# Loading the expert gate/up weights two chunks per DMA: row order inside a pair, landing semaphores, ring slots of the last half item, and the matching transposes of the tokens

A Trainium2 kernel in raw Bass, reviewed for correctness before it was run.

## The reference

~~~python
import math
import jax, jax.numpy as jnp
from jax import lax
import numpy as np
D_MODEL = 1024
BATCH = 1
SEQ = 512
DEPTH = 1
CHUNK = 64
Q_BLOCK = 128
D_CONV = D_MODEL // 2
CONV_WIDTH = 31
N_DIFF_HEADS = 4
DIFF_HEAD_DIM = 64
VALUE_HEAD_DIM = 2 * DIFF_HEAD_DIM
D_ATTN = N_DIFF_HEADS * VALUE_HEAD_DIM
D_IN = 2 * D_CONV + 3 * D_ATTN
REL_BUCKETS = 32
REL_MAX_DIST = 128
N_EXPERTS = 32
TOP_K = 4
D_FF = D_MODEL
SWIGLU_LIMIT = 7.0
SWIGLU_ALPHA = 1.702
MOE_BLOCK = 128
EPS = 1e-5
kernel_name = "hybrid_conv_diffattn_moe_block"
def rms_norm(x, g):
    xf = x.astype(jnp.float32)
    y = xf * lax.rsqrt(jnp.mean(xf * xf, axis=-1, keepdims=True) + EPS)
    return (y * g.astype(jnp.float32)).astype(x.dtype)
def layer_norm(x, g, b):
    xf = x.astype(jnp.float32)
    mu = jnp.mean(xf, axis=-1, keepdims=True)
    xc = xf - mu
    y = xc * lax.rsqrt(jnp.mean(xc * xc, axis=-1, keepdims=True) + EPS)
    return (y * g.astype(jnp.float32) + b.astype(jnp.float32)).astype(x.dtype)
def t5_bucket(rel):
    nb = REL_BUCKETS // 2
    max_exact = nb // 2
    ret = jnp.where(rel > 0, nb, 0)
    n = jnp.abs(rel)
    nf = jnp.maximum(n, 1).astype(jnp.float32)
    large = max_exact + (jnp.log(nf / max_exact) / math.log(REL_MAX_DIST / max_exact)
                         * (nb - max_exact)).astype(jnp.int32)
    large = jnp.minimum(large, nb - 1)
    return ret + jnp.where(n < max_exact, n, large)
def conv_mixer(a, g, conv_w, conv_b, ln_g, ln_b):
    u = a * jax.nn.sigmoid(g)
    kern = conv_w[:, None, :].astype(u.dtype)
    y = lax.conv_general_dilated(u, kern, window_strides=(1,),
                                 padding=[(CONV_WIDTH - 1, 0)],
                                 dimension_numbers=('NWC', 'WIO', 'NWC'),
                                 feature_group_count=D_CONV)
    y = layer_norm(y + conv_b, ln_g, ln_b)
    return jax.nn.silu(y)
def diff_attention(q, k, v, q_g, k_g, lam_qk, subln_g, rel_bias, lambda_init):
    B, S = q.shape[0], q.shape[1]
    q = rms_norm(q, q_g).transpose(0, 2, 3, 1, 4)
    k = rms_norm(k, k_g).transpose(0, 2, 3, 1, 4)
    v = v.transpose(0, 2, 1, 3)
    lf = lam_qk.astype(jnp.float32)
    lam = jnp.exp(jnp.sum(lf[0] * lf[1])) - jnp.exp(jnp.sum(lf[2] * lf[3])) + lambda_init
    scale = DIFF_HEAD_DIM ** -0.5
    table = rel_bias.astype(jnp.float32)
    outs = []
    for qb in range(S // Q_BLOCK):
        q0 = qb * Q_BLOCK
        end = q0 + Q_BLOCK
        qi = q[:, :, :, q0:end]
        kj = k[:, :, :, :end]
        vj = v[:, :, :end]
        s = jnp.einsum('bhmqd,bhmkd->bhmqk', qi, kj).astype(jnp.float32) * scale
        qpos = jnp.arange(q0, end, dtype=jnp.int32)[:, None]
        kpos = jnp.arange(end, dtype=jnp.int32)[None, :]
        bias = table[t5_bucket(kpos - qpos)].transpose(2, 0, 1)
        s = s + bias[None, :, None]
        allowed = (kpos // CHUNK) <= (qpos // CHUNK)
        s = jnp.where(allowed, s, -jnp.inf)
        p = jax.nn.softmax(s, axis=-1)
        pd = p[:, :, 0] - lam * p[:, :, 1]
        outs.append(jnp.einsum('bhqk,bhkv->bhqv', pd.astype(v.dtype), vj))
    o = jnp.concatenate(outs, axis=2)
    o = rms_norm(o, subln_g) * (1.0 - lambda_init)
    return o.transpose(0, 2, 1, 3).reshape(B, S, D_ATTN)
def moe_ffn(h, router_w, router_b, w_gate_up, b_gate_up, w_down, b_down):
    B, S, D = h.shape
    N = B * S
    xt = h.reshape(N, D)
    logits = (xt @ router_w).astype(jnp.float32) + router_b.astype(jnp.float32)
    top_vals, top_idx = lax.top_k(logits, TOP_K)
    gates = jax.nn.softmax(top_vals, axis=-1)
    NK = N * TOP_K
    e_flat = top_idx.reshape(-1)
    t_flat = jnp.arange(NK, dtype=jnp.int32) // TOP_K
    g_flat = gates.reshape(-1)
    order = jnp.argsort(e_flat)
    e_sorted = e_flat[order]
    counts = jnp.bincount(e_flat, length=N_EXPERTS)
    padded = (counts + MOE_BLOCK - 1) // MOE_BLOCK * MOE_BLOCK
    pad_end = jnp.cumsum(padded)
    pad_start = pad_end - padded
    start = jnp.cumsum(counts) - counts
    rank = jnp.arange(NK, dtype=jnp.int32) - start[e_sorted]
    dest = pad_start[e_sorted] + rank
    n_blocks = -(-NK // MOE_BLOCK) + N_EXPERTS
    L = n_blocks * MOE_BLOCK
    buf_tok = jnp.full((L,), N, dtype=jnp.int32).at[dest].set(t_flat[order])
    buf_gate = jnp.zeros((L,), jnp.float32).at[dest].set(g_flat[order])
    block_start = jnp.arange(n_blocks, dtype=jnp.int32) * MOE_BLOCK
    block_expert = jnp.minimum(jnp.searchsorted(pad_end, block_start, side='right'), N_EXPERTS - 1)
    x_pad = jnp.concatenate([xt, jnp.zeros((1, D), xt.dtype)], axis=0)
    xb = x_pad[buf_tok].reshape(n_blocks, MOE_BLOCK, D)
    def expert_block(args):
        xblk, e = args
        gu = xblk @ w_gate_up[e] + b_gate_up[e]
        gate = jnp.minimum(gu[:, 0::2], SWIGLU_LIMIT)
        lin = jnp.clip(gu[:, 1::2], -SWIGLU_LIMIT, SWIGLU_LIMIT)
        act = gate * jax.nn.sigmoid(SWIGLU_ALPHA * gate) * (lin + 1.0)
        return act @ w_down[e] + b_down[e]
    yb = lax.map(expert_block, (xb, block_expert)).reshape(L, D)
    y = jnp.zeros((N + 1, D), jnp.float32).at[buf_tok].add(yb.astype(jnp.float32) * buf_gate[:, None])
    return y[:N].astype(h.dtype).reshape(B, S, D)
def setup_inputs(seed: int = 0) -> dict:
    key = jax.random.key(seed)
    ks = jax.random.split(key, 21)
    f32 = jnp.float32
    def nrm(k, shape, scale):
        return jax.random.normal(k, shape, f32) * scale
    return {
        "x": nrm(ks[0], (BATCH, SEQ, D_MODEL), 1.0),
        "norm_mix_g": 1.0 + nrm(ks[1], (DEPTH, D_MODEL), 0.02),
        "w_in": nrm(ks[2], (DEPTH, D_MODEL, D_IN), D_MODEL ** -0.5),
        "conv_w": nrm(ks[3], (DEPTH, CONV_WIDTH, D_CONV), CONV_WIDTH ** -0.5),
        "conv_b": nrm(ks[4], (DEPTH, D_CONV), 0.01),
        "conv_ln_g": 1.0 + nrm(ks[5], (DEPTH, D_CONV), 0.02),
        "conv_ln_b": nrm(ks[6], (DEPTH, D_CONV), 0.01),
        "q_norm_g": 1.0 + nrm(ks[7], (DEPTH, 2, DIFF_HEAD_DIM), 0.02),
        "k_norm_g": 1.0 + nrm(ks[8], (DEPTH, 2, DIFF_HEAD_DIM), 0.02),
        "lambda_qk": nrm(ks[9], (DEPTH, 4, DIFF_HEAD_DIM), 0.1),
        "subln_g": 1.0 + nrm(ks[10], (DEPTH, VALUE_HEAD_DIM), 0.02),
        "rel_bias": nrm(ks[11], (REL_BUCKETS, N_DIFF_HEADS), 0.5),
        "w_out": nrm(ks[12], (DEPTH, D_CONV + D_ATTN, D_MODEL), (D_CONV + D_ATTN) ** -0.5),
        "norm_ffn_g": 1.0 + nrm(ks[13], (DEPTH, D_MODEL), 0.02),
        "router_w": nrm(ks[14], (DEPTH, D_MODEL, N_EXPERTS), D_MODEL ** -0.5),
        "router_b": nrm(ks[15], (DEPTH, N_EXPERTS), 0.01),
        "w_gate_up": nrm(ks[16], (DEPTH, N_EXPERTS, D_MODEL, 2 * D_FF), D_MODEL ** -0.5),
        "b_gate_up": nrm(ks[17], (DEPTH, N_EXPERTS, 2 * D_FF), 0.01),
        "w_down": nrm(ks[18], (DEPTH, N_EXPERTS, D_FF, D_MODEL), D_FF ** -0.5),
        "b_down": nrm(ks[19], (DEPTH, N_EXPERTS, D_MODEL), 0.01),
    }
def reference(x, norm_mix_g, w_in, conv_w, conv_b, conv_ln_g, conv_ln_b, q_norm_g, k_norm_g,
              lambda_qk, subln_g, rel_bias, w_out, norm_ffn_g, router_w, router_b,
              w_gate_up, b_gate_up, w_down, b_down):
    B, S, _ = x.shape
    h = x
    for layer in range(DEPTH):
        lambda_init = 0.8 - 0.6 * math.exp(-0.3 * layer)
        u = rms_norm(h, norm_mix_g[layer])
        proj = u @ w_in[layer]
        a, g, q, k, v = jnp.split(
            proj, [D_CONV, 2 * D_CONV, 2 * D_CONV + D_ATTN, 2 * D_CONV + 2 * D_ATTN], axis=-1)
        conv_out = conv_mixer(a, g, conv_w[layer], conv_b[layer], conv_ln_g[layer], conv_ln_b[layer])
        q = q.reshape(B, S, N_DIFF_HEADS, 2, DIFF_HEAD_DIM)
        k = k.reshape(B, S, N_DIFF_HEADS, 2, DIFF_HEAD_DIM)
        v = v.reshape(B, S, N_DIFF_HEADS, VALUE_HEAD_DIM)
        attn_out = diff_attention(q, k, v, q_norm_g[layer], k_norm_g[layer], lambda_qk[layer],
                                  subln_g[layer], rel_bias, lambda_init)
        mixed = jnp.concatenate([conv_out, attn_out], axis=-1)
        h = h + mixed @ w_out[layer]
        hn = rms_norm(h, norm_ffn_g[layer])
        h = h + moe_ffn(hn, router_w[layer], router_b[layer], w_gate_up[layer], b_gate_up[layer],
                        w_down[layer], b_down[layer])
    return h
_drawn_inputs = setup_inputs
def setup_inputs(seed=0):
    import zlib
    import numpy as np
    out = dict(_drawn_inputs(seed))
    spreads = {}
    factors = {'conv_b': 3.393, 'conv_ln_b': 3.882, 'router_b': 3.047, 'b_gate_up': 8.0, 'b_down': 8.0}
    for name, (base, spread) in spreads.items():
        noise = np.random.default_rng([zlib.crc32(name.encode()), seed]).standard_normal(out[name].shape)
        drawn = base * np.exp(spread * noise) if base else spread * noise
        out[name] = __import__('jax').numpy.asarray(drawn.astype(out[name].dtype))
    for name, factor in factors.items():
        out[name] = (out[name] * factor).astype(out[name].dtype)
    return out
~~~

## The kernel before

This version passed the check below.

Parts that the change does not touch are left out, as marked.

~~~python
import math
from contextlib import ExitStack
import concourse.bass as bass
from concourse import mybir
F32 = mybir.dt.float32
F32R = mybir.dt.float32r
I32 = mybir.dt.int32
U32 = mybir.dt.uint32
ALU = mybir.AluOpType
ACT = mybir.ActivationFunctionType
AX = mybir.AxisListType
P = 128
S, D = 512, 1024
T, KT = S // P, D // P
DC = 512
TAPS = 31
H, DH, DV = 4, 64, 128
BUCKETS, CHUNK = 32, 64
E, TOPK, FF = 32, 4, 1024
LIMIT, ALPHA = 7.0, 1.702
SILU_LIMIT = ALPHA * LIMIT / (1.0 + math.exp(-ALPHA * LIMIT))
EPS = 1e-5
LAMBDA_INIT = 0.8 - 0.6 * math.exp(-0.3 * 0)
SCALE = DH ** -0.5
MASKED = -1e30
STATIC = 3
HALF_SLOTS = 64
HALVES_N = 15
FULLS_N = E - STATIC - HALVES_N
OVER = 20
FULL_COLS = E + OVER + 4
HALF_COLS = HALVES_N + OVER + 5
FULL_AT, HALF_AT = STATIC + HALVES_N - 1, STATIC - 1
NOWHERE = 1 << 20
REL = S + P
CW = 2048
RING, FRONT_RING, HI = 12, 6, 3
N_FRONT = 14
AHEAD = 3
PER_ITEM = 12
UP, DOWN = 8, 4
PE_TAPS, FIRST_TAPS = 24, 16
# ... lines 43 to 58 left out
def build(nc, x, norm_mix_g, w_in, conv_w, conv_b, conv_ln_g, conv_ln_b, q_norm_g, k_norm_g,
# ... lines 60 to 62 left out
    with ctx:
# ... lines 64 to 66 left out
        def sem(name):
            return ctx.enter_context(nc.semaphore(name))
# ... lines 69 to 110 left out
        FULL_OUT, FULL_IN, HALF_IN, HALF_OUT = 2, 3, 4, 5
# ... lines 112 to 129 left out
        PAD = TAPS - 1
# ... lines 131 to 196 left out
        psum = ctx.enter_context(nc.psum_tensor("psum", [P, 8 * 512], F32))
        def bank(i, n=1):
            return psum[:, i * 512:(i + n) * 512]
        bias_rows = nc.dram_tensor("bias_rows", [H, P * REL], F32).ap()
        hn_rows = nc.dram_tensor("hn_rows", [S, D], F32).ap()
# ... lines 202 to 265 left out
        W_OUT = [(0, 0), (1, 0), (0, 1), (1, 1)]
        ROW_BANK, U_BANK, CW_BANK = (4, 5, 6, 7), (0, 1, 4, 5), 7
        IN_PART = {4: (2, 0), 5: (2, 1), 6: (3, 0), 7: (3, 1), 8: (4, 0), 9: (4, 1)}
        V_BANK, QK_BANK = (5, 6, 7, 7), (0, 4)
        TURN_AFTER = {(5, 2): (0, 0), (5, 3): (0, 1), (6, 0): (0, 2), (6, 1): (0, 3), (7, 2): (1, 0), (7, 3): (1, 1)}
        TURN_BANK, VALUE_BANK, SPARE_BANK = 4, 5, 7
        ALONE = 13
# ... lines 273 to 279 left out
        DVE_TAPS = len(dve_taps)
        CONV_END, MEAN, CENTRE, SQUARE, VARIANCE, DEVIATION, NORM, SILU, SPLIT, FIRST_TILE = 3, 4, 4, 4, 5, 5, 6, 6, 7, 8
        TAPS_BESIDE = 8
        HALVES = (slice(0, S // 2), slice(S // 2, S))
        BESIDE_TILES = H * T - FIRST_TILE
        CONV_BANK = [SPARE_BANK] * BESIDE_TILES
        PE_TAPS_BESIDE = (0, 8, 8, 8)
        VALUES_BESIDE = {0: 1, 6: 2, 7: 3}
        LOGITS, RANKS, GROUPS = (2, 3, 2, 4), (2, 3, 3, 5), P // E
        units = [(qb, h) for qb in range(T) for h in range(H)]
        FRONT_SLOT = [0, 1, 2, 3, 4, 5, 0, 1, 2, 3, 0, 1, 2, 3]
        FRONT_USES = [FRONT_SLOT.count(s) for s in range(RING)]
        def slot(number):
            return (number + FRONT_RING) % RING
        def loads(body, number):
            return (body + number // PER_ITEM + FRONT_USES[slot(number)] + 1) * 16
        def chunk(body, number):
            return body * PER_ITEM + number + N_FRONT
        def hi_of(number):
            return (number + N_FRONT) % HI
        def full(p):
            return 2 * p + 2 if isinstance(p, int) else p * 2 + 2
        def half(p):
            return 2 * p + 1 if isinstance(p, int) else p * 2 + 1
        def up_chunk(item, k):
            return chunk(item - 1, UP + k)
        def down_chunk(item, j):
            return chunk(item, 2 * UP + j)
        def full_chunk(p, n):
            return p * PER_ITEM + 38 + n
        FIRST_HI = HI
        consts_total, small_total = [0], [0]
        block = ctx.enter_context(nc.Block())
        @block.sync
        def _(sp):
            for t in range(T):
                sp.dma_start(h1[:, t, :], x[t * P:(t + 1) * P, :]).then_inc(x_loaded[t], 16)
            for c in range(N_FRONT):
# ... lines 318 to 325 left out
                if c < 4:
                    first = (c % 2) * DC + (c // 2) * 256
                    src, parts = w_in[:, first:first + 256], KT
                    if c == 0:
                        sp.dma_start(ring[:, 0, 0:CW // 2].rearrange("p (k n) -> p k n", k=4),
                                     src[0:512, :].rearrange("(k p) n -> p k n", p=P)).then_inc(half_loaded, 16)
                        sp.dma_start(ring[:, 0, CW // 2:CW].rearrange("p (k n) -> p k n", k=4),
                                     src[512:1024, :].rearrange("(k p) n -> p k n", p=P)).then_inc(slot_loaded[0], 16)
                        continue
                elif c < 10:
                    g, kh = IN_PART[c]
                    src, parts = w_in[kh * 512:(kh + 1) * 512, g * DC:(g + 1) * DC], 4
                else:
                    n, kh = W_OUT[c - 10]
                    src, parts = w_out[kh * 512:(kh + 1) * 512, n * 512:(n + 1) * 512], 4
                sp.dma_start(ring[:, FRONT_SLOT[c], :].rearrange("p (k n) -> p k n", k=parts),
                             src.rearrange("(k p) n -> p k n", p=P)).then_inc(slot_loaded[FRONT_SLOT[c]], 16)
            def load_up(number, expert, k):
                sp.dma_start(ring[:, slot(number), :], w_gate_up[expert, k * P:(k + 1) * P, :]
                             ).then_inc(slot_loaded[slot(number)], 16)
            def load_down(number, expert, j):
                src = w_down[expert, j * 2 * P:(j + 1) * 2 * P, :].rearrange("(p k) n -> p (k n)", p=P)
                sp.dma_start(ring[:, slot(number), :], src).then_inc(slot_loaded[slot(number)], 16)
            def load_first(m):
                if m < 2 * UP:
                    load_up(m, m // UP, m % UP)
                else:
                    load_down(m, 0, m - 2 * UP)
            sp.wait_ge(chunk_used, 11)
# ... lines 355 to 371 left out
            for m in range(8, 2 * UP + DOWN):
                if m == PER_ITEM - 3:
                    sp.wait_ge(hn_stored, 16 * T)
                if m == PER_ITEM - 2:
                    sp.wait_ge(bhl_ready, 2)
                if m == PER_ITEM - 1:
                    sp.wait_ge(bhl_moved, 16)
                if m >= PER_ITEM:
                    sp.wait_ge(chunk_used, chunk(0, m) - PER_ITEM + 1)
                elif m >= FRONT_RING:
                    last = max(c for c in range(N_FRONT) if FRONT_SLOT[c] == slot(m))
                    sp.wait_ge(chunk_used, last + 1)
                load_first(m)
            def up_of(item, expert):
                for k in range(UP):
                    sp.wait_ge(chunk_used, up_chunk(item, k) - PER_ITEM + 1)
                    sp.dma_start(ring[:, slot(UP + k), :],
                                 w_gate_up[bass.ds(expert, 1), k * P:(k + 1) * P, :]
                                 .rearrange("a p n -> (a p) n")).then_inc(slot_loaded[slot(UP + k)], 16)
            def down_of(item, expert, first=2 * UP):
                for j in range(DOWN):
                    n = first + j
                    sp.wait_ge(chunk_used, chunk(item, n) - PER_ITEM + 1)
                    sp.dma_start(ring[:, slot(n), :],
                                 w_down[bass.ds(expert, 1), j * 2 * P:(j + 1) * 2 * P, :]
                                 .rearrange("a (p k) n -> (a p) (k n)", p=P)).then_inc(slot_loaded[slot(n)], 16)
            def expert_at(table_i, index):
                return sp.value_load(table_i[0:1, bass.ds(index, 1)], min_val=0, max_val=E - 1)
            for k in range(UP):
                sp.wait_ge(chunk_used, up_chunk(2, k) - PER_ITEM + 1)
                load_up(UP + k, 2, k)
            for j in range(DOWN):
                sp.wait_ge(chunk_used, down_chunk(1, j) - PER_ITEM + 1)
                load_down(2 * UP + j, 1, j)
            sp.wait_ge(items_ready, 1)
            last = sp.value_load(last_pair_i[0:1, 0:1], min_val=HALVES_N, max_val=HALVES_N + OVER)
            up_of(half(1), expert_at(half_e_i, 1))
            for j in range(DOWN):
                sp.wait_ge(chunk_used, down_chunk(2, j) - PER_ITEM + 1)
                load_down(2 * UP + j, 2, j)
            with sp.Fori(1, last) as p:
                e_full = expert_at(full_e_i, p + FULL_AT)
                e_half = expert_at(half_e_i, p)
                e_next = expert_at(half_e_i, p + 1)
                up_of(full(p), e_full)
                down_of(half(p), e_half)
                up_of(half(p) + 2, e_next)
                down_of(full(p), e_full)
            down_of(half(last), expert_at(half_e_i, last), UP)
        @block.gpsimd
        def _(pool):
            n = 0
            def const(ins):
                nonlocal n
                n += 1
                ins.then_inc(consts, 1)
                pool.wait_ge(consts, n)
            const(nc.gpsimd.memset(ident[:, :], 0.0))
            const(nc.gpsimd.memset(tri[:, :], 1.0))
            const(nc.gpsimd.affine_select(out=ident[:, :], in_=ident[:, :], compare_op=ALU.not_equal,
                                          fill=1.0, base=0, pattern=[[-1, P]], channel_multiplier=1))
            const(nc.gpsimd.affine_select(out=tri[:, :], in_=tri[:, :], compare_op=ALU.is_gt,
# ... lines 434 to 509 left out
            pool.wait_ge(sel0_ready, T * (AHEAD - 1))
            nc.gpsimd.memset(xg[:, :], 0.0).then_inc(xg_cleared, 1)
            pool.wait_ge(slot0_ready, 1)
            gather(1, slot0_i[:, 1:2])
# ... lines 514 to 523 left out
            COPY = nc.gpsimd.tensor_copy
            TOKEN, GATE = slice(0, 1), slice(1, 2)
            def landed(n):
                pool.wait_ge(y_scattered, (n + 1) * 16)
                pool.sem_inc(y_free, 1)
            def scatter_full(n, place):
                pool.wait_ge(y_ready, n + 1)
                pool.sem_inc(pool_passed, 1)
# ... lines 532 to 544 left out
            def gather_half(p):
                pool.wait_ge(listed, 2 if isinstance(p, int) else p * 2 + 2)
                if not isinstance(p, int):
                    pool.wait_ge(xg_halfT_done, p - 1)
# ... lines 549 to 553 left out
            def move_half(p):
# ... lines 555 to 557 left out
                COPY(slots[:, HALF_OUT, GATE].bitcast(F32), slots[:, HALF_IN, GATE].bitcast(F32)).then_inc(list_moved, 1)
                pool.wait_ge(list_moved, 2 if isinstance(p, int) else p * 4 - 2)
                pool.sem_inc(gates_ready, 1)
            def move_full(p):
# ... lines 562 to 596 left out
        def _(act):
# ... lines 598 to 608 left out
            def hi_front(c):
                act.wait_ge(slot_loaded[FRONT_SLOT[c]], 16 * FRONT_SLOT[:c + 1].count(FRONT_SLOT[c]))
                if c >= HI:
                    act.wait_ge(chunk_used, c - HI + 1)
                nc.scalar.activation(whi[:, c % HI, :], ring[:, FRONT_SLOT[c], :], ACT.Copy).then_inc(hi_ready, 1)
            def turned_hi(first, last):
                for k in range(first, last):
                    act.wait_ge(xT_done, k + 1)
                    nc.scalar.activation(uT_hi[:, k, :], bank(k), ACT.Copy, scale=gmix[:, k:k + 1]).then_inc(uhi_done, 1)
            act.wait_ge(half_loaded, 16)
            nc.scalar.activation(whi[:, 0, 0:CW // 2], ring[:, 0, 0:CW // 2], ACT.Copy).then_inc(half_hi, 1)
            act.wait_ge(gmix_loaded, 16)
            turned_hi(0, 3)
            act.wait_ge(slot_loaded[0], 16)
            nc.scalar.activation(whi[:, 0, CW // 2:CW], ring[:, 0, CW // 2:CW], ACT.Copy).then_inc(hi_ready, 1)
            turned_hi(3, KT)
            hi_front(1)
# ... lines 626 to 642 left out
            hi_front(4)
            def diagonals(first, last):
                act.wait_ge(cw_ready, 1)
                act.wait_ge(chunk_used, 6 if last <= FIRST_TAPS else 8)
# ... lines 647 to 713 left out
            def o_out(i):
# ... lines 715 to 720 left out
                nc.scalar.activation(o, o, ACT.Square, scale=inv_sum[:, i:i + 1],
                                     accum_out=so[:, i:i + 1]).then_inc(o_evac, 1)
            def o_root(first, end):
                of = slice(first * H, end * H)
                act.wait_ge(o_evac, 2 * H * end)
# ... lines 726 to 780 left out
            def root(t):
                act.wait_ge(h1_done, t + 1)
                nc.scalar.activation(hn[:, t, :], h1[:, t, :], ACT.Square, accum_out=ss2[:, t:t + 1]).then_inc(act_step, 1)
                act.wait_ge(act_step, T + t + 1)
                nc.scalar.activation(rstd2[:, t:t + 1], ss2[:, t:t + 1], ACT.Sqrt, bias=eps, scale=1.0 / D).then_inc(ss2_done, 1)
# ... lines 786 to 794 left out
                nc.scalar.activation(lgT[:, :], bank(LOGITS[t])[:, 0:P], ACT.Copy).then_inc(lgT_evac, 1)
            def store(t):
                act.wait_ge(hn_ready, t + 1)
                act.dma_start(hn_rows[t * P:(t + 1) * P, :], hn[:, t, :]).then_inc(hn_stored, 16)
            def gates_exp(t):
                act.wait_ge(top_ready, t + 1)
                nc.scalar.activation(gates[:, t, 0:4], top8[:, t, 0:4], ACT.Exp, bias=gates[:, t, 4:5],
                                     accum_out=gates[:, t, 5:6]).then_inc(gate_exp, 1)
            def hi_item(body, number):
                act.wait_ge(slot_loaded[slot(number)], loads(body, number))
                act.wait_ge(chunk_used, chunk(body, number) - HI + 1)
                nc.scalar.activation(whi[:, hi_of(number), :], ring[:, slot(number), :], ACT.Copy).then_inc(hi_ready, 1)
            hi_item(0, 0)
            act.wait_ge(scores_done, len(units))
            bias_high()
            o_high(T - 1)
            root(0)
            turned(0)
            root(1)
# ... lines 814 to 841 left out
            def aT_out(n, high=aT_hi):
                for half in range(2):
                    act.wait_ge(aT_done, n * 2 + half + 1)
                    nc.scalar.activation(high[:, half * 4:half * 4 + 4, :], bank(6 + half), ACT.Copy,
                                         scale=1.0 / ALPHA).then_inc(aT_hi_done, 1)
            def y_out(n, place=FULL_OUT):
                act.wait_ge(chunk_used, down_chunk(n, DOWN - 1) + 1)
                act.wait_ge(gates_ready, n + 1)
                act.wait_ge(y_free, n + 1)
                nc.scalar.activation(y_sb[:, :], bank(4, 2), ACT.Copy,
                                     scale=slots[:, place, 1:2].bitcast(F32)).then_inc(y_ready, 1)
            def y_half_out(n, source=4, end=2 * UP + DOWN):
                act.wait_ge(chunk_used, chunk(n, end))
                act.wait_ge(gates_ready, n + 1)
                act.wait_ge(y_free, n)
                nc.scalar.activation(y_half[:, :], bank(source), ACT.Copy,
                                     scale=slots[:, HALF_OUT, 1:2].bitcast(F32)).then_inc(y_ready, 1)
            def high_of(place, where, arrived, passed):
                act.wait_ge(slot_loaded[where], arrived)
                act.wait_ge(chunk_used, passed)
                nc.scalar.activation(whi[:, place, :], ring[:, where, :], ACT.Copy).then_inc(hi_ready, 1)
            def hi_up(p, k):
                before = up_chunk(full(p), k - HI) if k >= HI else down_chunk(full(p) - 2, k + 1)
                high_of((38 + k) % HI, slot(UP + k), loads(full(p) - 1, UP + k), before + 1)
            def hi_down(p, j):
                if j == HI:
                    before = down_chunk(full(p), 0)
                elif isinstance(p, int) and p == 0:
                    before = down_chunk(1, j + 1)
                else:
                    before = up_chunk(full(p), UP - HI + j)
                high_of((46 + j) % HI, slot(2 * UP + j), loads(full(p), 2 * UP + j), before + 1)
            def silu_full(item):
                act.wait_ge(up_done, item + 1)
                if not (isinstance(item, int) and item == 0):
                    act.wait_ge(act_ready, item)
                for part in range(2):
                    cols = slice(part * 512, (part + 1) * 512)
                    nc.scalar.activation(sig[:, cols], bank(2 * part, 2).rearrange("p (f two) -> p two f", two=2)[:, 0, :],
                                         ACT.Silu, scale=ALPHA).then_inc(sig_ready, 1)
            def silu_half(item):
                act.wait_ge(up_done, item + 1)
                act.wait_ge(act_ready, item)
                nc.scalar.activation(sig[:, 0:512], bank(0, 2).rearrange("p (f two) -> p two f", two=2)[:, 0, :],
                                     ACT.Silu, scale=ALPHA).then_inc(sig_half_ready, 1)
            def aT_half_out(p):
# ... lines 888 to 956 left out
        def _(dve):
# ... lines 958 to 963 left out
            TT = nc.vector.tensor_tensor
            TS = nc.vector.tensor_scalar
            STT = nc.vector.scalar_tensor_tensor
            COPY = nc.vector.tensor_copy
# ... lines 968 to 973 left out
            def lo_front(c):
                dve.wait_ge(hi_ready, c + 1)
                TT(wlo[:, FRONT_SLOT[c], :], ring[:, FRONT_SLOT[c], :], whi[:, c % HI, :].bitcast(F32),
                   ALU.subtract).then_inc(lo_ready, 1)
            def turned_lo(first, last):
                for k in range(first, last):
                    dve.wait_ge(uhi_done, k + 1)
                    STT(out=uT_lo[:, k, :], in0=bank(k), scalar=gmix[:, k:k + 1], in1=uT_hi[:, k, :].bitcast(F32),
                        op0=ALU.mult, op1=ALU.subtract).then_inc(u_ready, 1)
            dve.wait_ge(half_hi, 1)
            TT(wlo[:, 0, 0:CW // 2], ring[:, 0, 0:CW // 2], whi[:, 0, 0:CW // 2].bitcast(F32), ALU.subtract).then_inc(half_lo, 1)
            turned_lo(0, 3)
            dve.wait_ge(hi_ready, 1)
            TT(wlo[:, 0, CW // 2:CW], ring[:, 0, CW // 2:CW], whi[:, 0, CW // 2:CW].bitcast(F32), ALU.subtract).then_inc(lo_ready, 1)
            turned_lo(3, KT)
            lo_front(1)
# ... lines 990 to 1159 left out
            for i in range(len(units)):
# ... lines 1161 to 1167 left out
                if i in beside:
                    beside[i]()
            def o_norm(first, end):
                of = slice(first * H, end * H)
                dve.wait_ge(o_std, 1 if end < T else 2)
# ... lines 1173 to 1217 left out
            def position(t):
# ... lines 1219 to 1221 left out
                link(STT(out=pos[:, t, :], in0=bank(RANKS[t])[:, 0:E], scalar=1.0, in1=mask[:, t, 0, :], op0=ALU.add, op1=ALU.mult))
                TS(sel_rows[:, t, :], place[:, :], pos[:, t, 0:1], None, ALU.is_equal).then_inc(rows_chosen, 1)
            def dense_gates():
                dve.wait_ge(gate_exp, T)
# ... lines 1226 to 1245 left out
            def add_down_bias(t):
                dve.wait_ge(bias_dn_done, t + 1)
                TT(h1[:, t, :], bank(4, 2), h1[:, t, :], ALU.add).then_inc(bias_dn_added, 1)
            def lo_item(body, number):
                dve.wait_ge(hi_ready, chunk(body, number) + 1)
                TT(wlo[:, slot(number), :], ring[:, slot(number), :], whi[:, hi_of(number), :].bitcast(F32),
                   ALU.subtract).then_inc(lo_ready, 1)
# ... lines 1253 to 1289 left out
            def order():
                nc.vector.memset(full_e[:, E + OVER:FULL_COLS], 0.0).then_inc(tables_ready, 1)
                nc.vector.memset(half_e[:, HALVES_N + 1:HALF_COLS], 0.0).then_inc(tables_ready, 1)
                nc.vector.memset(half_e_i[0:1, HALVES_N + 1:HALF_COLS], 0).then_inc(tables_ready, 1)
                nc.vector.memset(half_off[:, HALVES_N + 1:HALF_COLS], float(NOWHERE)).then_inc(tables_ready, 1)
                nc.vector.memset(half_off[:, 0:HALVES_N + 1], 0.0).then_inc(tables_ready, 1)
# ... lines 1296 to 1311 left out
                COPY(table[:, 72:73], flag).then_inc(tables_ready, 1)
                TS(table[:, 0:E], iota_e[0:96, :], rank, first, ALU.is_equal, ALU.mult).then_inc(tables_ready, 1)
                TT(f96[0:96, 5:6], flag, limit, ALU.mult).then_inc(tables_ready, 1)
            def places():
# ... lines 1316 to 1321 left out
            def items():
# ... lines 1323 to 1326 left out
                COPY(half_e[:, 0:HALVES_N + 1], halves).then_inc(tables_ready, 1)
                COPY(half_e_i[0:1, 0:HALVES_N + 1], halves[0:1, :]).then_inc(tables_ready, 1)
                COPY(full_off[:, E:E + OVER], bank(5)[:, 192:192 + OVER]).then_inc(tables_ready, 1)
                TS(last_pair_i[0:1, 0:1], bank(5)[0:1, 192 + OVER:193 + OVER], float(HALVES_N), None, ALU.add).then_inc(tables_ready, 1)
                dve.wait_ge(tables_ready, 17)
                COPY(full_e_i[0:1, :], full_e[0:1, :]).then_inc(items_ready, 1)
            def expert_at(table_i, index):
                return dve.value_load(table_i[0:1, bass.ds(index, 1)], min_val=0, max_val=E - 1)
            def choose_list(b, expert, offset, of_half):
                own = slice(expert, expert + 1) if isinstance(expert, int) else bass.ds(expert, 1)
                where = pos[:, :, own]
# ... lines 1338 to 1491 left out
        def _(pe):
            MM = nc.tensor.matmul
            def split_mm(o, s_hi, s_lo, m_hi, m_lo, first, last):
                MM(o, s_hi, m_hi, start=first, stop=False)
                MM(o, s_lo, m_hi, start=False, stop=False)
# ... lines 1497 to 1504 left out
            def bias_row(h):
                MM(bank(ROW_BANK[h]), tab_b[:, h, :], oneh[:, 0:512], start=True, stop=True)
                MM(bank(0)[:, h * P:(h + 1) * P], tab_b[:, h, :], oneh[:, 512:REL], start=True, stop=True).then_inc(brow_done, 1)
            def turn_qk(which, t):
                pe.wait_ge(qk_scaled, which * T + t + 1)
# ... lines 1510 to 1636 left out
            def tile_of_conv(j):
# ... lines 1638 to 1640 left out
                for before in range(j):
                    if CONV_BANK[before] == CONV_BANK[j] and CONV_BANK[j] not in CONV_BANK[before + 1:j]:
                        pe.wait_ge(h1_conv, before + 1)
                if CONV_BANK[j] == VALUE_BANK + 1 and j == CONV_BANK.index(VALUE_BANK + 1):
                    pe.wait_ge(o_evac, 2 * len(units))
# ... lines 1646 to 1674 left out
            for i in range(len(units)):
# ... lines 1676 to 1689 left out
                for kb in range(qb + 1):
                    ins = nc.tensor.transpose(bank(TURN_BANK)[:, kb * P:(kb + 1) * P], pd[:, i % 2, kb * P:(kb + 1) * P], ident[:, :])
                ins.then_inc(pdT_done, 1)
                if i + 1 == len(units):
                    for t in range(T - 1):
                        turn_o(t)
                if i >= 1:
                    values(i - 1)
            values(len(units) - 1)
            def out_half(t, n):
                pe.wait_ge(mix_attn, t + 1)
                if t == 0 and n == 1:
                    pe.wait_ge(lo_ready, N_FRONT)
                    pe.wait_ge(h1_conv, 2 * T)
                if t == 0 and n == 0:
                    pe.wait_ge(o_evac, 2 * len(units))
                if t >= 2:
                    pe.wait_ge(h1_done, t - 1)
                o = 6 - 2 * (t % 2)
# ... lines 1709 to 1735 left out
            def turn_lg(t):
                pe.wait_ge(lgT_evac, t + 1)
                MM(bank(LOGITS[t])[:, P:P + E], lgT[:, :], fold[:, :], start=True, stop=True).then_inc(logits_done, 1)
            def ranks_of_earlier(t):
                if t == 1:
# ... lines 1741 to 1748 left out
            def ranks(t):
                pe.wait_ge(mask_ready, t + 1)
                MM(bank(RANKS[t])[:, 0:E], tri_r[:, :], mask_r[:, t, :], start=(t == 0), stop=True).then_inc(rank_done, 1)
            def first_slots_of(t):
                for e in range(1, AHEAD):
                    pe.wait_ge(sel0_ready, (AHEAD - 1) * t + e)
                    ins = MM(bank(4)[:, 496 + e:497 + e], sel0[:, t, e - 1, :], token_no[:, t:t + 1],
                             start=(t == 0 and e == 1), stop=(t == T - 1 and e == AHEAD - 1))
                if t == T - 1:
                    ins.then_inc(slot0_done, 1)
            def first_rows(t, half):
                pe.wait_ge(rows_chosen, t + 1)
                pe.wait_ge(hn_ready, t + 1)
                if t == 0:
                    pe.wait_ge(h1_done, T - 1)
                for k in range(4):
                    d = (half * 4 + k) * P
                    ins = MM(bank(6 + half)[:, k * P:(k + 1) * P], hn[:, t, d:d + P], sel_rows[:, t, :],
                             start=(t == 0 and k == 0), stop=(t == T - 1 and k == 3))
                if t == T - 1:
                    ins.then_inc(xgT_done, 1)
            out_half(0, 1)
            out_half(0, 0)
            turn_o(T - 1)
            out_half(1, 0)
            turn_h1(0)
            out_half(1, 1)
# ... lines 1776 to 1814 left out
            def prefix():
                pe.wait_ge(tables_ready, 8)
                MM(bank(4)[0:96, 128:129], tri[0:96, 0:96], table[:, 72:73], start=True, stop=True).then_inc(sort_step, 1)
            def item_table():
                pe.wait_ge(tables_ready, 12)
                pe.wait_ge(numbers_ready, 5)
                MM(bank(5)[:, 128:128 + E + OVER], e96[:, :], table[:, 0:E + OVER], start=True, stop=True)
                MM(bank(5)[:, 192:193 + OVER], ones[0:96, :], table[:, E + OVER:73], start=True, stop=True).then_inc(sort_step, 1)
            def turn_gates():
                pe.wait_ge(gd_ready, 1)
                for t in range(T):
                    ins = nc.tensor.transpose(bank(4)[0:3 * E, t * P:(t + 1) * P], mask[:, t, :, :].rearrange("p r e -> p (r e)"),
                                              ident[:, :])
                ins.then_inc(gdT_done, 1)
            def transpose_xg(n):
                pe.wait_ge(xg_loaded, n * 16)
                if isinstance(n, int) and n == 1:
                    pe.wait_ge(xgT_ready, 2)
                else:
                    pe.wait_ge(aT_ready, n * 2 if not isinstance(n, int) or n > 2 else 2)
                for half in range(2):
                    for k in range(4):
                        ins = nc.tensor.transpose(bank(6 + half)[:, k * P:(k + 1) * P],
                                                  xg[:, (half * 4 + k) * P:(half * 4 + k + 1) * P], ident[:, :])
                    ins.then_inc(xgT_done, 1)
            def act_pair(j):
                return act_sb[:, j * 2 * P:(j + 1) * 2 * P].rearrange("p (f two) -> p f two", two=2)
            def transpose_act(n):
                pe.wait_ge(act_ready, n + 1)
                for half in range(2):
                    for k in range(4):
                        ins = nc.tensor.transpose(bank(6 + half)[:, k * P:(k + 1) * P],
                                                  act_pair(half * 2 + k // 2)[:, :, k % 2], ident[:, :])
                    ins.then_inc(aT_done, 1)
            def turn_half(p):
                pe.wait_ge(xg_half_loaded, p * 16)
                for k in range(4):
                    ins = nc.tensor.transpose(bank(7)[:, k * P:(k + 1) * P], xg_half[:, k * P:(k + 1) * P], ident[:, :])
                ins.then_inc(xg_halfT_done, 1)
            def turn_half_act(n):
                pe.wait_ge(act_ready, n + 1)
                for k in range(4):
                    ins = nc.tensor.transpose(bank(6)[:, k * P:(k + 1) * P], act_pair(k // 2)[:, :, k % 2], ident[:, :])
                ins.then_inc(aT_half_done, 1)
            def use_up(body, number, k):
                pe.wait_ge(lo_ready, chunk(body, number) + 1)
                W_hi, W_lo = whi[:, hi_of(number), :], wlo[:, slot(number), :]
                for o in range(4):
                    cols = slice(o * 512, (o + 1) * 512)
                    ins = split_mm(bank(o), xT_hi[:, k, :], xT_lo[:, k, :], W_hi[:, cols], W_lo[:, cols],
                                   first=(k == 0), last=False)
                ins.then_inc(chunk_used, 1)
            def bias_up(n):
                pe.wait_ge(sel_up_ready, n + 1)
                for o in range(4):
                    rows = slice(2 * E * (o % 2), 2 * E * (o % 2 + 1))
                    cols = slice(o // 2 * 1024, o // 2 * 1024 + 512)
                    ins = MM(bank(o), sel_up[rows, :], b_hl[rows, cols], start=False, stop=True)
                ins.then_inc(up_done, 1)
            def bias_half(n):
                pe.wait_ge(sel_up_ready, n + 1)
                for o in range(2):
                    ins = MM(bank(o), sel_up[:, :], b_hl[:, o * 1024:o * 1024 + 512], start=False, stop=True)
                ins.then_inc(up_done, 1)
            def use_up_half(item, k):
                pe.wait_ge(slot_loaded[slot(UP + k)], loads(item - 1, UP + k))
                x_cols = slice(k // 4 * 64, k // 4 * 64 + 64)
                for o in range(2):
                    for t in range(2):
                        ins = MM(bank(o)[t * 64:(t + 1) * 64, :], xT_half[:, k % 4, x_cols],
                                 ring[:, slot(UP + k), (2 * o + t) * 512:(2 * o + t + 1) * 512], start=(k == 0), stop=False)
                ins.then_inc(chunk_used, 1)
            def use_down_half(item, j, bank_of=4, first=2 * UP):
                number = first + j
                pe.wait_ge(slot_loaded[slot(number)], loads(item, number))
                for kk in range(2):
                    k = 2 * j + kk
                    a_cols = slice(k % 4 // 2 * 64, k % 4 // 2 * 64 + 64)
                    for t in range(2):
                        ins = MM(bank(bank_of)[t * 64:(t + 1) * 64, :], aT_half[:, k // 4 * 2 + k % 2, a_cols],
                                 ring[:, slot(number), kk * D + t * 512:kk * D + (t + 1) * 512], start=(k == 0), stop=(k == KT - 1))
                ins.then_inc(chunk_used, 1)
            def use_full(n, number):
                pe.wait_ge(lo_ready, n + 1)
                place = (number - UP + 38) % HI if number < 2 * UP else (number - 2 * UP + 46) % HI
                return whi[:, place, :], wlo[:, slot(number), :]
            def use_up_full(p, k):
                W_hi, W_lo = use_full(full_chunk(p, k), UP + k)
                for o in range(4):
                    cols = slice(o * 512, (o + 1) * 512)
                    ins = split_mm(bank(o), xT_hi[:, k, :], xT_lo[:, k, :], W_hi[:, cols], W_lo[:, cols],
                                   first=(k == 0), last=False)
# ... lines 1907 to 1916 left out
            def bias_down(t):
# ... lines 1918 to 1924 left out
                ins.then_inc(bias_dn_done, 1)
            def use_down(body, number, j):
                pe.wait_ge(lo_ready, chunk(body, number) + 1)
                W_hi, W_lo = whi[:, hi_of(number), :], wlo[:, slot(number), :]
                for kk in range(2):
# ... lines 1930 to 1975 left out
            def up_full(p):
                pe.wait_ge(lin_ready, full(p))
                pe.wait_ge(xgT_ready, p * 2 + 6)
                for k in range(UP):
# ... lines 1980 to 2002 left out
            def down_full(p):
                transpose_xg(p + 3)
                pe.wait_ge(y_ready, full(p))
                pe.wait_ge(listed, p * 2 + 5)
                for j in range(DOWN):
# ... lines 2008 to 2032 left out
            with pe.Fori(1, last) as p:
                up_full(p)
                down_half(p)
                up_half(p)
                down_full(p)
            turn_half_act(half(last))
            pe.wait_ge(lin_ready, half(last) + 1)
            pe.wait_ge(aT_half_ready, last)
            for j in range(DOWN):
                use_down_half(half(last), j, 0, UP)
_INS = ["x", "norm_mix_g", "w_in", "conv_w", "conv_b", "conv_ln_g", "conv_ln_b", "q_norm_g", "k_norm_g",
        "lambda_qk", "subln_g", "rel_bias", "w_out", "norm_ffn_g", "router_w", "router_b",
        "w_gate_up", "b_gate_up", "w_down", "b_down"]
def kernel(**inputs):
    import numpy as np
    import concourse.bacc as bacc
    from concourse.bass_utils import run_bass_kernel_spmd
    nc = bacc.Bacc("TRN2", target_bir_lowering=False, num_devices=1)
    arrays, args = {}, []
# ... lines 2052 to 2057 left out
    for name, a in arrays.items():
        args.append(nc.dram_tensor(name, a.shape, mybir.dt.from_np(a.dtype), kind="ExternalInput").ap())
    args.append(nc.dram_tensor("out", (S, D), F32, kind="ExternalOutput").ap())
# ... lines 2061 to 2064 left out
~~~

## The change

The gate/up weight stream of the MoE is moved in pairs of 128-row chunks, so that one DMA brings 16 KiB of contiguous DRAM to each partition instead of 8 KiB. Within a pair, partition p takes rows 2p and 2p+1 of a 256-row block. The token side takes every second column before its transpose, so that the contraction still matches. A pair signals only its even slot's semaphore, so waits for later items go through `pair_of`. The last half item's down weights move to the even slots, whose counts stay current.

~~~diff
--- before.py
+++ after.py
@@ -294,8 +294,10 @@
         def loads(body, number):
             return (body + number // PER_ITEM + FRONT_USES[slot(number)] + 1) * 16
         def chunk(body, number):
             return body * PER_ITEM + number + N_FRONT
+        def pair_of(number):
+            return slot(number // 2 * 2) if number % (2 * UP) >= UP and number < 2 * UP else slot(number)
         def hi_of(number):
             return (number + N_FRONT) % HI
         def full(p):
             return 2 * p + 2 if isinstance(p, int) else p * 2 + 2
@@ -340,10 +342,10 @@
                     src, parts = w_out[kh * 512:(kh + 1) * 512, n * 512:(n + 1) * 512], 4
                 sp.dma_start(ring[:, FRONT_SLOT[c], :].rearrange("p (k n) -> p k n", k=parts),
                              src.rearrange("(k p) n -> p k n", p=P)).then_inc(slot_loaded[FRONT_SLOT[c]], 16)
             def load_up(number, expert, k):
-                sp.dma_start(ring[:, slot(number), :], w_gate_up[expert, k * P:(k + 1) * P, :]
-                             ).then_inc(slot_loaded[slot(number)], 16)
+                rows = w_gate_up[expert, k // 2 * 2 * P:(k // 2 + 1) * 2 * P, :].rearrange("(p k) n -> p k n", k=2)
+                sp.dma_start(ring[:, slot(number), :], rows[:, k % 2, :]).then_inc(slot_loaded[slot(number)], 16)
             def load_down(number, expert, j):
                 src = w_down[expert, j * 2 * P:(j + 1) * 2 * P, :].rearrange("(p k) n -> p (k n)", p=P)
                 sp.dma_start(ring[:, slot(number), :], src).then_inc(slot_loaded[slot(number)], 16)
             def load_first(m):
@@ -382,25 +384,24 @@
                     last = max(c for c in range(N_FRONT) if FRONT_SLOT[c] == slot(m))
                     sp.wait_ge(chunk_used, last + 1)
                 load_first(m)
             def up_of(item, expert):
-                for k in range(UP):
-                    sp.wait_ge(chunk_used, up_chunk(item, k) - PER_ITEM + 1)
-                    sp.dma_start(ring[:, slot(UP + k), :],
-                                 w_gate_up[bass.ds(expert, 1), k * P:(k + 1) * P, :]
-                                 .rearrange("a p n -> (a p) n")).then_inc(slot_loaded[slot(UP + k)], 16)
-            def down_of(item, expert, first=2 * UP):
+                for k in range(0, UP, 2):
+                    sp.wait_ge(chunk_used, up_chunk(item, k + 1) - PER_ITEM + 1)
+                    sp.dma_start(ring[:, slot(UP + k):slot(UP + k) + 2, :].rearrange("p k n -> p (k n)"),
+                                 w_gate_up[bass.ds(expert, 1) if not isinstance(expert, int) else slice(expert, expert + 1),
+                                           k * P:(k + 2) * P, :]
+                                 .rearrange("a (p k) n -> (a p) (k n)", k=2)).then_inc(slot_loaded[slot(UP + k)], 16)
+            def down_of(item, expert, first=2 * UP, step=1):
                 for j in range(DOWN):
-                    n = first + j
+                    n = first + j * step
                     sp.wait_ge(chunk_used, chunk(item, n) - PER_ITEM + 1)
                     sp.dma_start(ring[:, slot(n), :],
                                  w_down[bass.ds(expert, 1), j * 2 * P:(j + 1) * 2 * P, :]
                                  .rearrange("a (p k) n -> (a p) (k n)", p=P)).then_inc(slot_loaded[slot(n)], 16)
             def expert_at(table_i, index):
                 return sp.value_load(table_i[0:1, bass.ds(index, 1)], min_val=0, max_val=E - 1)
-            for k in range(UP):
-                sp.wait_ge(chunk_used, up_chunk(2, k) - PER_ITEM + 1)
-                load_up(UP + k, 2, k)
+            up_of(2, 2)
             for j in range(DOWN):
                 sp.wait_ge(chunk_used, down_chunk(1, j) - PER_ITEM + 1)
                 load_down(2 * UP + j, 1, j)
             sp.wait_ge(items_ready, 1)
@@ -416,9 +417,9 @@
                 up_of(full(p), e_full)
                 down_of(half(p), e_half)
                 up_of(half(p) + 2, e_next)
                 down_of(full(p), e_full)
-            down_of(half(last), expert_at(half_e_i, last), UP)
+            down_of(half(last), expert_at(half_e_i, last), UP, 2)
         @block.gpsimd
         def _(pool):
             n = 0
             def const(ins):
@@ -800,9 +801,10 @@
                 act.wait_ge(top_ready, t + 1)
                 nc.scalar.activation(gates[:, t, 0:4], top8[:, t, 0:4], ACT.Exp, bias=gates[:, t, 4:5],
                                      accum_out=gates[:, t, 5:6]).then_inc(gate_exp, 1)
             def hi_item(body, number):
-                act.wait_ge(slot_loaded[slot(number)], loads(body, number))
+                landed = slot_loaded[pair_of(number) if body > 0 else slot(number)]
+                act.wait_ge(landed, loads(body, number))
                 act.wait_ge(chunk_used, chunk(body, number) - HI + 1)
                 nc.scalar.activation(whi[:, hi_of(number), :], ring[:, slot(number), :], ACT.Copy).then_inc(hi_ready, 1)
             hi_item(0, 0)
             act.wait_ge(scores_done, len(units))
@@ -855,23 +857,23 @@
                 act.wait_ge(gates_ready, n + 1)
                 act.wait_ge(y_free, n)
                 nc.scalar.activation(y_half[:, :], bank(source), ACT.Copy,
                                      scale=slots[:, HALF_OUT, 1:2].bitcast(F32)).then_inc(y_ready, 1)
-            def high_of(place, where, arrived, passed):
-                act.wait_ge(slot_loaded[where], arrived)
+            def high_of(place, where, landing, arrived, passed):
+                act.wait_ge(slot_loaded[landing], arrived)
                 act.wait_ge(chunk_used, passed)
                 nc.scalar.activation(whi[:, place, :], ring[:, where, :], ACT.Copy).then_inc(hi_ready, 1)
             def hi_up(p, k):
                 before = up_chunk(full(p), k - HI) if k >= HI else down_chunk(full(p) - 2, k + 1)
-                high_of((38 + k) % HI, slot(UP + k), loads(full(p) - 1, UP + k), before + 1)
+                high_of((38 + k) % HI, slot(UP + k), pair_of(UP + k), loads(full(p) - 1, UP + k), before + 1)
             def hi_down(p, j):
                 if j == HI:
                     before = down_chunk(full(p), 0)
                 elif isinstance(p, int) and p == 0:
                     before = down_chunk(1, j + 1)
                 else:
                     before = up_chunk(full(p), UP - HI + j)
-                high_of((46 + j) % HI, slot(2 * UP + j), loads(full(p), 2 * UP + j), before + 1)
+                high_of((46 + j) % HI, slot(2 * UP + j), slot(2 * UP + j), loads(full(p), 2 * UP + j), before + 1)
             def silu_full(item):
                 act.wait_ge(up_done, item + 1)
                 if not (isinstance(item, int) and item == 0):
                     act.wait_ge(act_ready, item)
@@ -1695,8 +1697,10 @@
                         turn_o(t)
                 if i >= 1:
                     values(i - 1)
             values(len(units) - 1)
+            def every_second(rows, k):
+                return rows[:, k // 2 * 2 * P:(k // 2 + 1) * 2 * P].rearrange("p (d two) -> p d two", two=2)[:, :, k % 2]
             def out_half(t, n):
                 pe.wait_ge(mix_attn, t + 1)
                 if t == 0 and n == 1:
                     pe.wait_ge(lo_ready, N_FRONT)
@@ -1761,10 +1765,9 @@
                 pe.wait_ge(hn_ready, t + 1)
                 if t == 0:
                     pe.wait_ge(h1_done, T - 1)
                 for k in range(4):
-                    d = (half * 4 + k) * P
-                    ins = MM(bank(6 + half)[:, k * P:(k + 1) * P], hn[:, t, d:d + P], sel_rows[:, t, :],
+                    ins = MM(bank(6 + half)[:, k * P:(k + 1) * P], every_second(hn[:, t, :], half * 4 + k), sel_rows[:, t, :],
                              start=(t == 0 and k == 0), stop=(t == T - 1 and k == 3))
                 if t == T - 1:
                     ins.then_inc(xgT_done, 1)
             out_half(0, 1)
@@ -1834,9 +1837,9 @@
                     pe.wait_ge(aT_ready, n * 2 if not isinstance(n, int) or n > 2 else 2)
                 for half in range(2):
                     for k in range(4):
                         ins = nc.tensor.transpose(bank(6 + half)[:, k * P:(k + 1) * P],
-                                                  xg[:, (half * 4 + k) * P:(half * 4 + k + 1) * P], ident[:, :])
+                                                  every_second(xg[:, :], half * 4 + k), ident[:, :])
                     ins.then_inc(xgT_done, 1)
             def act_pair(j):
                 return act_sb[:, j * 2 * P:(j + 1) * 2 * P].rearrange("p (f two) -> p f two", two=2)
             def transpose_act(n):
@@ -1848,9 +1851,9 @@
                     ins.then_inc(aT_done, 1)
             def turn_half(p):
                 pe.wait_ge(xg_half_loaded, p * 16)
                 for k in range(4):
-                    ins = nc.tensor.transpose(bank(7)[:, k * P:(k + 1) * P], xg_half[:, k * P:(k + 1) * P], ident[:, :])
+                    ins = nc.tensor.transpose(bank(7)[:, k * P:(k + 1) * P], every_second(xg_half[:, :], k), ident[:, :])
                 ins.then_inc(xg_halfT_done, 1)
             def turn_half_act(n):
                 pe.wait_ge(act_ready, n + 1)
                 for k in range(4):
@@ -1876,17 +1879,18 @@
                 for o in range(2):
                     ins = MM(bank(o), sel_up[:, :], b_hl[:, o * 1024:o * 1024 + 512], start=False, stop=True)
                 ins.then_inc(up_done, 1)
             def use_up_half(item, k):
-                pe.wait_ge(slot_loaded[slot(UP + k)], loads(item - 1, UP + k))
+                if k % 2 == 0:
+                    pe.wait_ge(slot_loaded[pair_of(UP + k)], loads(item - 1, UP + k))
                 x_cols = slice(k // 4 * 64, k // 4 * 64 + 64)
                 for o in range(2):
                     for t in range(2):
                         ins = MM(bank(o)[t * 64:(t + 1) * 64, :], xT_half[:, k % 4, x_cols],
                                  ring[:, slot(UP + k), (2 * o + t) * 512:(2 * o + t + 1) * 512], start=(k == 0), stop=False)
                 ins.then_inc(chunk_used, 1)
-            def use_down_half(item, j, bank_of=4, first=2 * UP):
-                number = first + j
+            def use_down_half(item, j, bank_of=4, first=2 * UP, step=1):
+                number = first + j * step
                 pe.wait_ge(slot_loaded[slot(number)], loads(item, number))
                 for kk in range(2):
                     k = 2 * j + kk
                     a_cols = slice(k % 4 // 2 * 64, k % 4 // 2 * 64 + 64)
@@ -2038,9 +2042,9 @@
             turn_half_act(half(last))
             pe.wait_ge(lin_ready, half(last) + 1)
             pe.wait_ge(aT_half_ready, last)
             for j in range(DOWN):
-                use_down_half(half(last), j, 0, UP)
+                use_down_half(half(last), j, 0, UP, 2)
 _INS = ["x", "norm_mix_g", "w_in", "conv_w", "conv_b", "conv_ln_g", "conv_ln_b", "q_norm_g", "k_norm_g",
         "lambda_qk", "subln_g", "rel_bias", "w_out", "norm_ffn_g", "router_w", "router_b",
         "w_gate_up", "b_gate_up", "w_down", "b_down"]
 def kernel(**inputs):
~~~

## The check

The check is the build for the chip, then a run in the instruction-level simulator with its race detector on. The run must end, and the outputs must be finite and agree with the reference within bounds. The ways it can end:

A. it passes
B. a data race: two accesses to the same memory (SBUF, PSUM or DRAM) that nothing orders, a PSUM bank conflict among them
C. a semaphore race: a wait that different increments can meet, or an increment or clear that is not ordered with a wait and can change what the wait sees
D. deadlock or hang: instructions wait on each other for ever, whether the build finds the cycle, the simulator stops, or the run times out
E. NaN or inf turns up in an output or on the way
F. wrong values: finite, but they differ from the reference by more than the check allows
G. a read of memory that was never written or still holds another tile's data, or an access out of bounds
H. the build refuses the kernel: no space, an operand or instruction that the hardware rules do not allow, or a check of the builder such as low-precision accumulation
I. the chip stops the program with an error

## The review, before the run

**Row order against token order.** This place could give finite wrong values.
- The paired load `"a (p k) n -> (a p) (k n)"` puts row k·128+2p in slot 2+k and row k·128+2p+1 in slot 3+k, for even k.
- The single `load_up` takes `rows[:, k % 2, :]` of the same 256-row block, so it places the same rows for items 0 and 1.
- `every_second(rows, k)` selects columns (k//2)·256+2d+k%2, which is the same permutation.
- All three producers shown are converted: `first_rows` (item 0), `transpose_xg` (later full items) and `turn_half`.
- For halves, `x_cols = k // 4 * 64` means partitions 64–127 of `xg_half` hold features 512 and up. Chunk 4+k then needs 512+(k//2)·256+2d+k%2, and `every_second(xg_half[:, :], k)` gives that.
- The down weights and `act_pair` are untouched. The bias matmuls contract over experts, so they are unaffected.

**Semaphore counts.**
- Up numbers 8..15 sit in slots 2..9, and `pair_of` maps them to slots 2, 4, 6, 8.
- `FRONT_USES` is 3,3 for slots 2,3; 1,1 for slots 4,5; and 0 for slots 6–9. `number // PER_ITEM` also agrees within each pair. `loads` of an odd number is therefore valid on the even semaphore.
- Slot 2 gets 3 front loads plus item 1, which is 64. Item 2 makes it 80 = `loads(1, 8)`, and item 3 makes it 96 = `loads(2, 8)`.
- Slot 6 has one item-0 load, then 32 after item 1 = `loads(0, 12)`.
- Item 1 is still loaded singly, and `hi_item` keeps `slot(number)` when `body` is 0. Item 2 has body 1 and uses the pair.
- Dynamic full items go through `hi_up`, which now waits on `pair_of(UP + k)`. Halves wait on even k, and the in-order PE covers odd k.
- Down slots 10, 11, 0, 1 are outside the pairs.

**The last down projection.** It must avoid the stale odd semaphores.
- Both sides use numbers 8, 10, 12, 14, hence slots 2, 4, 6, 8.
- With h = `half(last)`, slot 2 has 3+h loads before it, and the new one gives h+4 = `loads(h, 8)/16`. Slot 6 gives 1+h+1 = `loads(h, 12)/16`.
- The loader waits for 12h+11+2j, which is up chunk 2j of h plus one: exactly the last reader of that slot.
- `chunk_used` still gains four, so totals are unchanged.

**Reuse of ring slots.**
- A pair waits on `up_chunk(item, k + 1) - PER_ITEM + 1`, the later of the two previous uses. PE order covers the earlier one.
- For full items the chain from ACT through `hi_ready`, DVE, `lo_ready` and PE to `chunk_used` orders the ACT and DVE reads of both slots. `wlo` reuse rides on the same chain.
- The next increment of an even semaphore cannot come while the odd chunk's ACT wait is open, because the load requires that odd chunk to have been used.

**Deadlock.** A paired load now waits for at most one later chunk of the preceding item. PE reaches that chunk without the new load, and ring order equals use order.

**Shapes and legality.**
- The destination `ring[:, s:s+2, :]` ends at slot 9, so it never wraps. Both sides are [128, 4096].
- The size-1 `a` merge is already used in `down_of`.
- A step-2 operand to a PE transpose already exists in `act_pair`. `first_rows` puts the same pattern on a stationary operand.
- Nothing leaves `xg` or `xg_half`: the columns end at 1024 and 512.

**Numerics.** The permutation only reorders the K sum. The router path through `turn_h1` and `lgT` is separate, so expert choice does not move.

**Least trust.** The evacuation of banks 6 and 7 into `xT_hi`, `xT_lo` and `xT_half` is not shown. If it applied `norm_ffn_g` per partition and chunk, the new order would break it. Two `xgT_ready` counts per item suggest plain four-chunk copies, with the gain already in `hn`.

Chances: A 91%, B 2%, C 1%, D 1%, E 0.5%, F 3%, G 0.5%, H 1%, I 0%.

Forecast: A.

## The result

The version passed the check. It also gave the right result on a Trainium2 chip.

## Which parts matter

Each of these was run through the same check:

- the change without its part at lines 386 to 420 (from `for k in range(UP):`) of the kernel before: failed with a data race ("RaceCondition: Single-core race (core 0) / READ(ring_49) without proper synchronization with prior op WRITE(ring_49) that updates slot_loaded3 to 80, but this READ only waited on slot_loaded3 >= 64. The prior op is SDMA packets on HWDGE queue of SP (qSPDynamicHW) engines 0,1,2,3,4,5,6,7,8,9,10,11,12,13,14,15 (#48 on engine 0). / Prior Instruction I-244 :  SP DMACopy wait:S[chunk_used]>=24 out=[dt.float32@ring_49_set+6144:[[24576, 128], [1, 2048]]] in=[dt.float32@in_w_gate_up_set+4196352:[[4096, 128], [1, 2048]]] queue=qSPDynamicHW mode=Copy oob_is_err=Tr")

## Why

**One completion now stands for two slots.** Up numbers 8 to 15 sit in ring slots 2 to 9. `up_of` fills them two at a time and increments only `slot_loaded[slot(UP + k)]` for even k. Here every reader of a pair-loaded odd slot therefore waits on the even slot's semaphore, itself or through an instruction that it is ordered behind.
- For full items that is `pair_of(number) if body > 0 else slot(number)` in `hi_item` and `pair_of(UP + k)` in `hi_up`.
- For half items PE waits at even k with `if k % 2 == 0:`, and its program order covers odd k.

The run with a part left out decides this place. Without the change at lines 386 to 420 the static loads of item 2 are again eight single DMAs, each incrementing its own slot's semaphore. The reported write has ring offset 6144, which is slot 3. Its source offset is 4196352, which is expert 2 plus 2048, the second row of the first pair. Its wait `chunk_used>=24` equals `up_chunk(2, 1) - PER_ITEM + 1`, which is 35 − 12 + 1. So it is up chunk 1 of item 2, and it raises `slot_loaded3` to 80. The read had waited on that semaphore only to 64, which is `loads(0, 9)` from item 1. The new waits on the even semaphore are sound only with the paired load.

**The target values carry over.** `loads(body, number)` must agree inside a pair. `FRONT_USES` is 3, 3 for slots 2 and 3; 1, 1 for slots 4 and 5; and 0 for slots 6 to 9. The pairs (8,9), (10,11), (12,13) and (14,15) do not straddle 12, so `number // PER_ITEM` agrees too. Item 1 is still loaded singly, and `hi_item` keeps the slot's own semaphore when `body` is 0.

**Overwriting a pair.** The loader waits for `up_chunk(item, k + 1) - PER_ITEM + 1`, the later of the two old uses. For the first pair of item 2 that is 24. With `k` in place of `k + 1` it would be 23, and the DMA could overwrite slot 3 before its old chunk was used (not run).

**The last half item's down weights.** After item 1 the odd slots of 2 to 9 get no more increments. Slot 3 stands at 64. With the old step of 1, number 9 would raise it to 80, while `loads(half(last), 9)` asks for (h + 4) · 16 with h at least 31. That wait would never be met (not run). The step of 2 on both sides uses slots 2, 4, 6 and 8, whose counts are current: slot 2 reaches h + 4 loads and slot 6 reaches h + 2, as `loads` asks. The reuse wait is 12h + 11 + 2j, one past up chunk 2j of the same item.

**The numbers.** The paired load puts row (k//2)·256 + 2p + k%2 of the expert's matrix on partition p of the slot of chunk k. `load_up` selects the same rows through `rows[:, k % 2, :]`. `every_second` takes column (k//2)·256 + 2d + k%2 of its operand in `first_rows`, `transpose_xg` and `turn_half`. Weights and tokens are permuted alike, so the contraction only sums in another order. Leaving one of `first_rows`, `transpose_xg` and `turn_half` unconverted would give finite wrong values (not run).

**Not settled.** The run with a part left out stopped at its first race, so it says nothing about values or about the last item. The part left out also holds the loader's side of the step of 2, and no run isolates `every_second` or the step of 2. The evacuations into `xT_hi`, `xT_lo` and `xT_half` are in lines not printed; the pass shows that they agree with the new order.

## On a chip

This version did give the right result on a Trainium2 chip, so a correct chip run is shown, though not over many timings, and no speed is shown. One place where simulator and chip could differ is DMA completion: the Trainium skill, on its page "DMA: Bandwidth & Descriptors", states that only the full increment of 16 means all data has landed, and that two DMAs in flight on one semaphore can satisfy a wait early. The code keeps at most one load in flight per even semaphore, because the next paired load waits for `chunk_used` of its odd chunk, and the last down load for that of the even chunk in its slot.

## The review in hindsight

The forecast was right. The deciding step was the count of semaphores: "`loads` of an odd number is therefore valid on the even semaphore", together with "Item 2 has body 1 and uses the pair." The run without the paired loader failed exactly at item 2's odd chunk in slot 3, with 64 waited for and 80 needed.

The review also closed the least visible place, the stale odd semaphores behind the last down projection, with slot counts h + 4 and h + 2 and the reuse wait 12h + 11 + 2j; these agree with the code.

The place it trusted least, the evacuation of banks 6 and 7, was argued only from "Two `xgT_ready` counts per item suggest plain four-chunk copies". That is an inference about lines not printed, and the review marked it as such. No real flaw shows.

## What to carry to other kernels

When two DMAs are merged into one, list every reader of both buffers and check that each waits, itself or through an instruction that it is ordered behind, on the one semaphore that is still incremented; the loader and its readers must change together, as the race in the run with a part left out shows. Then look for later users of the semaphore that stopped counting, because a wait computed from a formula can ask for a value it no longer reaches. If the merge changes which row lands on which partition, write out the index for the weights and for every producer of the other operand.
